# Two-block network with convolution, memory attention, gated attention and feed-forward layers

A Trainium2 kernel in Tile, and a series of changes to it. Each change is traced through the code, then its result is given.

`Stream` loads weight chunks of 128 x 2048 fp32 by `nc.sync` DMA into `rawp`. ScalarE writes the rounded high part `wh`, VectorE or GpSimd writes the remainder `wl`, and `ada` items in the same stream are summed into `acc_ada` tiles. TensorE forms each product with `wh` and `wl` as three matmuls (high-high, high-low, low-high) that accumulate in PSUM, where `accp`, `psp` and `cvp` take 4, 3 and 1 of the 8 banks. Each `next` call prepares parts of later chunks, up to `HA` chunks ahead for `wh` and `LA` for `wl`, and `as_pair` takes two chunks before it issues their matmuls. Tile generates the waits between engines and gives each tile a slot of its tag at its first write.

## The inputs

The reference program's inputs, by name, type and shape:

~~~text
x: float32 [1, 256, 1024]
mem: float32 [1, 256, 1024]
norm_mix_g: float32 [2, 1024]
norm_mem_g: float32 [2, 1024]
norm_memsrc_g: float32 [2, 1024]
norm_ff_g: float32 [2, 1024]
mem_wq: float32 [2, 1024, 1024]
mem_wk: float32 [2, 1024, 1024]
mem_wv: float32 [2, 1024, 1024]
mem_wo: float32 [2, 1024, 1024]
ff_w1: float32 [2, 1024, 4096]
ff_w2: float32 [2, 4096, 1024]
conv_pw1_w: float32 [1, 1024, 2048]
conv_pw1_b: float32 [1, 2048]
conv_dw_w: float32 [1, 31, 1024]
conv_dw_b: float32 [1, 1024]
conv_ln_g: float32 [1, 1024]
conv_ln_b: float32 [1, 1024]
conv_pw2_w: float32 [1, 1024, 1024]
conv_pw2_b: float32 [1, 1024]
kv_norm_g: float32 [1024]
kvf_w: float32 [1024, 2064]
fgate_b: float32 [16]
fox_wq: float32 [1, 1024, 1024]
fox_wo: float32 [1, 1024, 1024]
final_norm_g: float32 [1024]
c_2: float32 [1, 1024]
w_ada_2: float32 [1, 1024, 9216]
b_ada_2: float32 [1, 9216]
norm_ff1_2: float32 [1, 1024]
w_ff1_gate_2: float32 [1, 1024, 2816]
w_ff1_up_2: float32 [1, 1024, 2816]
w_ff1_down_2: float32 [1, 2816, 1024]
norm_mix_2: float32 [1, 1024]
w_in_2: float32 [1, 1024, 5136]
w_gla_lr_2: float32 [1, 16, 256]
b_gla_lr_2: float32 [1, 256]
gla_norm_2: float32 [1, 128]
rel_bias_2: float32 [4, 32]
w_br_gla_2: float32 [1, 512, 1024]
w_br_moba_2: float32 [1, 512, 1024]
w_out_2: float32 [1, 1024, 1024]
norm_ff2_2: float32 [1, 1024]
w_ff2_gate_2: float32 [1, 1024, 2816]
w_ff2_up_2: float32 [1, 1024, 2816]
w_ff2_down_2: float32 [1, 2816, 1024]
norm_final_2: float32 [1024]
~~~

## The kernel

This version passes the check below. Parts that the changes do not touch are left out, as marked.

~~~python
import math
from contextlib import ExitStack
import numpy as np
import concourse.bass as bass
import concourse.tile as tile
from concourse import mybir
F32 = mybir.dt.float32
F32R = mybir.dt.float32r
BF16 = mybir.dt.bfloat16
U8 = mybir.dt.uint8
AF = mybir.ActivationFunctionType
ALU = mybir.AluOpType
AX = mybir.AxisListType
PSUM = bass.MemoryType.PSUM
P = 128
S = 256
D = 1024
KT = 8
F1 = 4096
F2 = 2816
NEG = -3.0e38
RMS_EPS = 1e-6
LN_EPS = 1e-5
ADA = 9
ADA_ORDER = (0, 1, 3, 4, 6, 7, 2, 5, 8)
GQ, GK, GV, GLR, GOG, MQ, MK, MV, GA, GB = 0, 256, 512, 1024, 1040, 1552, 2064, 2576, 3088, 4112
# ... lines 27 to 35 left out
VEC, NVEC = _vec_layout()
def plan():
    L = []
    def ws(tag, w, l, cols):
        L.append(("ws", tag, w, l, cols))
    def as_(tag, w, l, kts, c0):
        L.append(("as", tag, w, l, kts, c0))
    def mem_k(l, i):
        ws(("mk", l, i), "mem_wk", l, (256 * i, 256 * i + 128))
    def mem_v(l, i):
        ws(("mv", l, i), "mem_wv", l, (256 * i, 256 * i + 128))
    fill = [(mem_k, i) for i in range(4)] + [(mem_v, i) for i in range(4)]
    def filler(n):
        for _ in range(n):
            f, i = fill.pop(0)
            f(1, i)
    def gemm_as(tag, w, l, n, c0=0):
        for i in range(n):
            as_((tag, i), w, l, (2 * i, 2 * i + 1), c0)
# ... lines 55 to 62 left out
    def mem(l):
        for i in range(4):
            ws(("mq", l, i), "mem_wq", l, (256 * i, 256 * i + 128))
        gemm_as(("mo", l), "mem_wo", l, 4)
# ... lines 67 to 119 left out
FILL = {"ln": 2, "mem0": 2, "ff0": 2, "fox": 2, "mem1": 0}
FFLAG = 2
SWLAG = 1
PLAN = plan()
SMALL = ("fg", "glr")
BIG = [e for e in PLAN if e[0] not in SMALL]
def pack(inp):
    def W(name, l):
        w = np.asarray(inp[name])
        return w if l is None else w[l]
# ... lines 130 to 168 left out
def pack_ada(inp):
    w = np.asarray(inp["w_ada_2"])[0]
    return np.ascontiguousarray(
        w.reshape(4, 2, P, ADA, 1024).transpose(3, 0, 2, 1, 4)[list(ADA_ORDER)]).reshape(ADA * 4, P, 2048)
def pack_vec(inp):
    v = np.zeros((P, NVEC), np.float32)
    def put(n, a):
        o, w = VEC[n]
        v[:, o:o + w] = np.asarray(a).reshape(w, P).T
# ... lines 178 to 186 left out
    put("lnb", inp["conv_ln_b"])
    put("n1", inp["norm_ff1_2"])
    put("nm", inp["norm_mix_2"])
    put("n2", inp["norm_ff2_2"])
# ... lines 191 to 195 left out
def consts():
    i = np.arange(P)
    ident = np.eye(P, dtype=np.float32)
    caus = np.where(i[None, :] > i[:, None], np.float32(NEG), np.float32(0)).astype(np.float32)
    cm = np.concatenate([caus, np.zeros((P, P), np.float32), caus], 1)
    tri = (i[:, None] <= i[None, :]).astype(np.float32)
    tri2 = np.concatenate([tri, np.ones((P, P), np.float32)], 1)
    dl = np.zeros((P, 16), np.float32)
    for h in range(16):
        for g in range(4):
            dl[32 * g + h, h] = 1
    cst = np.concatenate([ident, cm, tri2, dl], 1)
    dm = np.zeros((P, 9, P), np.float32)
    lm = np.zeros((P, 8, P), np.float32)
    for n in range(7):
        s = 64 >> n
        for x in range(P):
            b = x // (2 * s) * 2 * s + s
            if x >= b:
                dm[b:x + 1, n, x] = 1
                lm[b - s:b, n, x] = 1
            else:
                dm[x + 1:b, n, x] = 1
    dm[:, 7] = (i[:, None] > i[None, :])
    dm[:, 8] = (i[:, None] <= i[None, :])
    lm[:, 7] = np.eye(P)
    dist = 255 - np.arange(384)
    n = np.maximum(dist, 0)
    nf = np.maximum(n, 1).astype(np.float32)
    large = 16 + (np.log(nf / np.float32(16)) / np.float32(math.log(128 / 16)) * np.float32(16)).astype(np.int32)
    large = np.minimum(large, 31)
    bk = np.where(n < 16, n, large)
    oh = np.zeros((32, 384), np.float32)
    oh[bk, np.arange(384)] = 1
    return cst, dm.reshape(P, 9 * P), lm.reshape(P, 8 * P), oh
class Stream:
    def __init__(self, k, wall, ada):
        self.k, self.wall, self.ada = k, wall, ada
        self.items = []
        self.pd = self.ph = self.pl = 0
        self.cur = 0
        self.raw, self.h, self.l = {}, {}, {}
        self.pos = {}
        self.pool_l = (0, 0)
        self.small = {}
    def set_order(self, n, ada_at):
        na = 0
        for c in range(n):
            while na < ADA * 4 and ada_at[na] <= c:
                self.items.append(("a", na))
                na += 1
            self.pos[c] = len(self.items)
            self.items.append(("w", c))
        self.n = n
    def _dma(self):
        kind, n = self.items[self.pd]
        t = self.k.rawp.tile([P, 2048], F32, tag="raw", name="raw")
        self.k.nc.sync.dma_start(t, (self.wall if kind == "w" else self.ada)[n])
        self.raw[self.pd] = t
        self.pd += 1
    def _hs(self):
        kind, n = self.items[self.ph]
        if kind == "w":
            t = self.k.whp.tile([P, 2048], F32R, tag="wh", name="wh")
            self.k.nc.scalar.activation(t, self.raw[self.ph], AF.Copy)
            self.h[n] = t
        self.ph += 1
    def _ls(self):
        kind, n = self.items[self.pl]
        r = self.raw.pop(self.pl)
        if kind == "w":
            t = self.k.wlp.tile([P, 2048], F32R, tag="wl", name="wl")
            e = self.k.nc.gpsimd if self.pool_l[0] <= n < self.pool_l[1] else self.k.nc.vector
            e.tensor_tensor(t, r, self.h[n].bitcast(F32), op=ALU.subtract)
            self.l[n] = t
        else:
            self.k.ada_step(n, r)
        self.pl += 1
    def pump(self, c, ha, la):
        def upto(x):
            return self.pos[min(x, self.n - 1)] + 1
        while self.ph < upto(c + ha):
            while self.pd <= self.ph:
                while self.pd >= self.pl + RAWB:
                    self._ls()
                self._dma()
            self._hs()
        while self.pl < upto(c + la):
            self._ls()
        while self.pd < min(len(self.items), self.pl + RAWB):
            self._dma()
    def next(self, tag, ha=None, la=None):
        c = self.cur
        assert BIG[c][1] == tag, (BIG[c], tag)
        self.pump(c, HA if ha is None else ha, LA if la is None else la)
        self.cur += 1
        return self.h.pop(c), self.l.pop(c)
HA, LA, RAWB, WB = 2, 1, 3, 3
class Kern:
    def __init__(self, tc, i, out, dbg=None, stop=None):
        self.tc, self.nc, self.i, self.out = tc, tc.nc, i, out
        self.stop, self.done = stop, False
    def vec(self, n, j=None):
        o, w = VEC[n]
        return self.vecs[:, o:o + w] if j is None else self.vecs[:, o + j:o + j + 1]
    def mm3(self, ps, terms):
        n = len(terms)
        for t, (lh, ll, rh, rl) in enumerate(terms):
            self.nc.tensor.matmul(ps, lh, rh, start=(t == 0), stop=False)
            self.nc.tensor.matmul(ps, lh, rl, start=False, stop=False)
            self.nc.tensor.matmul(ps, ll, rh, start=False, stop=(t == n - 1))
    def run_bg(self, n):
        for _ in range(min(n, len(self.bg))):
            self.bg.pop(0)()
    def ws(self, tag, hl, nt=2, nk=8):
        wh, wl = self.S.next(tag)
        wh = wh.rearrange("p (n k m) -> p n k m", n=nt, k=nk)
        wl = wl.rearrange("p (n k m) -> p n k m", n=nt, k=nk)
        h, l = hl
        res = []
        for n in range(nt):
            if n % 2 == 0:
                ps = self.psp.tile([P, 2, S], F32, tag="ps", name="ps")
                res.append(ps)
            self.mm3(ps[:, n % 2, :], [(wh[:, n, k], wl[:, n, k], h[:, k, :], l[:, k, :])
                                       for k in range(nk)])
        return res[0] if nt == 2 else res
    def new_acc(self):
        return [[self.accp.tile([P, 512], F32, tag="acc", name="acc") for _ in range(2)]
                for _ in range(2)]
    def as_mm(self, acc, T, half, wh, wl, j, h, l, first, last):
        nc = self.nc
        o = slice(half * 512, half * 512 + 512)
        ts = slice(T * P, T * P + P)
        nc.tensor.matmul(acc[T][half], h[:, ts], wh[:, j, o], start=first, stop=False)
        nc.tensor.matmul(acc[T][half], h[:, ts], wl[:, j, o], start=False, stop=False)
        nc.tensor.matmul(acc[T][half], l[:, ts], wh[:, j, o], start=False, stop=last)
    def as_full(self, acc, tag, hl2, first, last=False):
        wh, wl = self.S.next(tag)
        wh = wh.rearrange("p (j n) -> p j n", j=2)
        wl = wl.rearrange("p (j n) -> p j n", j=2)
        for j in range(2):
            for T in range(2):
                for half in range(2):
                    self.as_mm(acc, T, half, wh, wl, j, hl2[j][0], hl2[j][1],
                               first and j == 0, last and j == 1)
    def as_pair(self, acc, tags, hl4, firsts, done, feed=None, final=True):
        ws = []
        for n, t in enumerate(tags):
            wh, wl = self.S.next(t, *((1, 1) if n else ()))
            ws.append((wh.rearrange("p (j n) -> p j n", j=2), wl.rearrange("p (j n) -> p j n", j=2)))
        for T in range(2):
            for half in range(2):
                for c in range(2):
                    for j in range(2):
                        h, l = hl4[2 * c + j]
                        self.as_mm(acc, T, half, ws[c][0], ws[c][1], j, h, l,
                                   firsts and c == 0 and j == 0, final and c == 1 and j == 1)
                if T == 1 and half == 0 and feed is not None:
                    feed(0)
                if done is not None:
                    done(T, half)
        if feed is not None:
            feed(1)
    def rstd(self, ss, out, n=2, eps=RMS_EPS, dim=D):
        g = self.nc.gpsimd
        g.tensor_scalar(out, ss, 1.0 / dim, eps, op0=ALU.mult, op1=ALU.add)
        g.tensor_tensor(out, out, self.mhalf[:, :n], op=ALU.pow)
    def sumsq(self, T, ss):
        j = self.wk.tile([P, D], BF16, tag="junk", name="junk", bufs=1)
        self.nc.scalar.activation(j, self.X[:, T, :], AF.Square, accum_out=ss[:, T:T + 1])
    def feed(self, T, src, outs, mod=None):
        nc = self.nc
        ts = slice(T * P, T * P + P)
        for b in range(2):
            pt = self.psp.tile([P, 4, P], F32, tag="ps", name="pt")
# ... lines 372 to 374 left out
            for (h, l), g in outs:
                for j in range(4):
                    k = 4 * b + j
                    if mod is None:
                        nc.scalar.activation(h[:, k, ts], pt[:, j, :], AF.Copy, scale=g[:, k:k + 1])
                        nc.vector.scalar_tensor_tensor(l[:, k, ts], pt[:, j, :], g[:, k:k + 1],
                                                       h[:, k, ts].bitcast(F32),
                                                       op0=ALU.mult, op1=ALU.subtract)
                if mod is not None:
                    u = self.t2.tile([P, 4, P], F32, tag="t2", name="u")
                    for j in range(4):
                        k = 4 * b + j
                        nc.scalar.activation(h[:, k, ts], pt[:, j, :], AF.Identity,
                                             scale=g[:, k:k + 1], bias=mod[:, k:k + 1])
                        nc.vector.tensor_scalar(u[:, j, :], pt[:, j, :], g[:, k:k + 1], mod[:, k:k + 1],
                                                op0=ALU.mult, op1=ALU.add)
                    kk = slice(4 * b, 4 * b + 4)
                    nc.vector.tensor_tensor(l[:, kk, ts], u, h[:, kk, ts].bitcast(F32), op=ALU.subtract)
    def new_set(self):
        h = self.setp.tile([P, KT, S], F32R, tag="hs", name="hs")
        l = self.setp.tile([P, KT, S], F32R, tag="ls", name="ls")
        return h, l
    def fpair(self):
        return (self.fp.tile([P, 2, S], F32R, tag="fh", name="fh"),
                self.fp.tile([P, 2, S], F32R, tag="fl", name="fl"))
    def split(self, hl, src):
        self.nc.scalar.activation(hl[0], src, AF.Copy)
        self.nc.vector.tensor_tensor(hl[1], src, hl[0].bitcast(F32), op=ALU.subtract)
    def kts(self, hl):
        h, l = hl
        return [(h[:, k, :], l[:, k, :]) for k in range(h.shape[1])]
    def ada_step(self, n, r):
        nc = self.nc
        v, q = divmod(n, 4)
        v = ADA_ORDER[v]
        if q == 0:
            self.ada_acc = self.adap.tile([P, D], F32, tag="acc_ada", name="acc_ada")
            nc.gpsimd.memset(self.ada_acc, 0.0)
            nc.sync.dma_start(self.ada_acc[0:1, :], self.i["b_ada"][:, v * D:(v + 1) * D])
        a = self.ada_acc
        for j in range(2):
            nc.vector.scalar_tensor_tensor(a, r[:, j * D:(j + 1) * D], self.cact[:, 2 * q + j:2 * q + j + 1], a,
                                           op0=ALU.mult, op1=ALU.add)
        if q == 3:
            self.ada_ready.append((v, a))
    def ada_finish(self):
        nc = self.nc
        while self.ada_ready:
            v, a = self.ada_ready.pop(0)
            if v % 3 == 2:
                g = a
                for half in range(2):
                    ps = self.psp.tile([P, 512], F32, tag="ps", name="psg")
# ... lines 428 to 431 left out
            else:
                ps = self.psp.tile([P, 8], F32, tag="ps", name="psc")
# ... lines 434 to 437 left out
                if v % 3 == 0:
                    nc.vector.tensor_copy(c, ps)
                else:
                    nc.vector.scalar_tensor_tensor(c, ps, 1.0, self.vec(("n1", "nm", "n2")[v // 3]),
                                                   op0=ALU.add, op1=ALU.mult)
    def build(self):
        nc, tc = self.nc, self.tc
        with ExitStack() as ctx:
            E = ctx.enter_context
            self.cp = E(tc.tile_pool(name="cp", bufs=1))
            self.rawp = E(tc.tile_pool(name="rawp", bufs=RAWB))
            self.whp = E(tc.tile_pool(name="whp", bufs=WB))
            self.wlp = E(tc.tile_pool(name="wlp", bufs=WB))
            self.wk = E(tc.tile_pool(name="wk", bufs=2))
            self.t2 = E(tc.tile_pool(name="t2", bufs=5))
            self.setp = E(tc.tile_pool(name="setp", bufs=3))
            self.kvp = E(tc.tile_pool(name="kvp", bufs=4))
            self.accp = E(tc.tile_pool(name="accp", bufs=4, space=PSUM))
            self.psp = E(tc.tile_pool(name="psp", bufs=3, space=PSUM))
            dr = E(tc.tile_pool(name="dr", bufs=1, space=bass.MemoryType.DRAM))
            self.skew = [dr.tile([P, 384], F32, name=f"skew{h}") for h in range(4)]
            self.cvp = E(tc.tile_pool(name="cvp", bufs=1, space=PSUM))
# ... lines 460 to 462 left out
            self.S = Stream(self, self.i["wall"], self.i["ada"])
            n1 = [n for n, e in enumerate(BIG) if e[1] == ("mq", 0, 0)][0]
            nx = [n for n, e in enumerate(BIG) if e[1] == ("gu", 1, 0)][0]
            ny = [n for n, e in enumerate(BIG) if e[1] == (("dn", 1), 10)][0]
            nz = [n for n, e in enumerate(BIG) if e[1] == ("gq",)][0]
            at = [n1 + (nx - 4 - n1) * q // 28 for q in range(28)] + [nx + (ny - 4 - nx) * q // 4 for q in range(4)] \
                + [nz + 3 * q for q in range(4)]
            self.S.set_order(len(BIG), at)
            self.bg = []
            self.ada_ready = []
            self.gate = {}
# ... lines 474 to 476 left out
            self.adap = E(tc.tile_pool(name="adap", bufs=2))
            with ExitStack() as c1:
# ... lines 479 to 481 left out
            if self.stop:
                for T in range(2):
                    nc.sync.dma_start(self.out[T * P:(T + 1) * P, :], self.X[:, T, :])
    def at(self, name):
        if self.stop == name:
            self.done = True
        return self.done
    def start(self):
        nc, cp = self.nc, self.cp
        self.X = cp.tile([P, 2, D], F32, name="X")
        cst = cp.tile([P, 128 + 384 + 256 + 16], F32, name="cst")
        self.vecs = cp.tile([P, NVEC], F32, name="vecs")
        nc.sync.dma_start(self.X[:, 0, :], self.i["x"][0:P, :])
        nc.sync.dma_start(cst, self.i["cst"])
        nc.sync.dma_start(self.X[:, 1, :], self.i["x"][P:2 * P, :])
        nc.sync.dma_start(self.vecs, self.i["vec"])
        self.ident = cst[:, 0:128]
        self.cm = cst[:, 128:512]
        self.tri = cst[:, 512:768]
        self.delta = cst[:, 768:784]
        self.mhalf = cp.tile([P, 8], F32, name="mhalf")
        nc.gpsimd.memset(self.mhalf, -0.5)
        self.ones = cp.tile([P, P], F32, name="ones")
        nc.gpsimd.memset(self.ones, 1.0)
        self.cols = cp.tile([P, ADA, 8], F32, name="cols")
        self.cact = cp.tile([P, 8], F32, name="cact")
        nc.scalar.activation(self.cact, self.vec("c"), AF.Silu)
    def block1(self, c1):
        nc, tc = self.nc, self.tc
        if self.at("conv"):
            return
        self.fp = c1.enter_context(tc.tile_pool(name="fp", bufs=3))
        self.att = c1.enter_context(tc.tile_pool(name="att", bufs=2))
        self.mem(0)
        if self.at("mem0"):
            return
        self.ff(0)
        if self.at("ff0"):
            return
        self.fox()
        if self.at("fox"):
            return
        self.mem(1)
        if self.at("mem1"):
            return
        self.ff(1)
        if self.at("ff1"):
            return
    def mem_chunk(self, l, which, i):
        nc = self.nc
        ps = self.ws(("mk" if which == "k" else "mv", l, i), self.memT[l])
        if (l, which) not in self.KV:
            self.KV[l, which] = self.kvp.tile([P, 8, S], F32, tag="kv", name="kv")
# ... lines 535 to 537 left out
        else:
            vt = self.t2.tile([P, 2, S], F32, tag="t2", name="vt")
            nc.scalar.activation(vt, ps, AF.Copy)
            pt = self.psp.tile([P, 2, S], F32, tag="ps", name="pt")
# ... lines 542 to 545 left out
    def filler(self, n):
        for _ in range(n):
            q = self.K1[0]
            self.K1[0] += 1
            self.mem_chunk(1, "k" if q < 4 else "v", q % 4)
    def conv(self, cc):
        nc, tc = self.nc, self.tc
        cvp = cc.enter_context(tc.tile_pool(name="conv", bufs=1))
        U = cvp.tile([P, KT, S + 30], F32, name="U")
        Y = cvp.tile([P, KT, S], F32, name="Y")
        wdw = cvp.tile([P, KT, 31], F32, name="wdw")
        mt = self.kvp.tile([P, 8, S], F32, tag="kv", name="mem")
        mem = [mt.rearrange("p a b -> p (a b)")[:, T * D:(T + 1) * D] for T in range(2)]
        nc.sync.dma_start(mem[0], self.i["mem"][0:P, :])
        self.S.pump(0, HA, LA)
        nc.sync.dma_start(mem[1], self.i["mem"][P:2 * P, :])
        nc.sync.dma_start(wdw, self.i["wdw"])
        nc.gpsimd.memset(U[:, :, 0:30], 0.0)
        st = cvp.tile([P, 4], F32, name="st")
        rs = cvp.tile([P, 4], F32, name="rs")
        A = self.new_set()
        xn = [self.wk.tile([P, D], F32, tag="xn", name="xn") for _ in range(2)]
# ... lines 568 to 573 left out
        bp2 = self.wk.tile([P, D], F32, tag="xn", name="bp2")
        nc.sync.dma_start(bp2, self.i["b_pw2"].partition_broadcast(P))
        def mem_norm():
            for T in range(2):
                j = self.wk.tile([P, D], BF16, tag="junk", name="junk", bufs=1)
# ... lines 579 to 582 left out
        def mem_feed(b):
            self.feed_pair(mem, [(self.memT[0], self.vec("src0")), (self.memT[1], self.vec("src1"))], [b])
# ... lines 585 to 598 left out
        def run_taps(n):
            for _ in range(min(n, len(taps))):
                f, w = taps.pop(0)
                if w == 0 and f % 2 == 0:
                    self.cv[f // 2] = self.cvp.tile([P, 2, S], F32, tag="cv", name="cv")
                tap(f, w)
        self.S.pool_l = (3, 18)
        for i in range(8):
            ps = self.ws(("pw1", i), A)
            sg = self.t2.tile([P, S], F32, tag="t2", name="sg")
# ... lines 609 to 619 left out
        bst = cvp.tile([P, 2, 2, 6], F32, name="bst")
        def ln_tr(upto):
            nonlocal trs
            while trs < upto:
# ... lines 624 to 642 left out
        mv = cvp.tile([P, 2, 2], F32, name="mv")
        r2 = cvp.tile([P, 2], F32, name="r2")
        yn = [self.wk.tile([P, D], F32, tag="xn", name="yn") for _ in range(2)]
# ... lines 646 to 652 left out
        B = self.new_set()
        for b in range(4):
            pt = self.psp.tile([P, 2, S], F32, tag="ps", name="pt")
# ... lines 656 to 659 left out
            s = self.t2.tile([P, 2, S], F32, tag="t2", name="s")
# ... lines 661 to 665 left out
            nc.vector.tensor_tensor(B[1][:, 2 * b:2 * b + 2, :], s, B[0][:, 2 * b:2 * b + 2, :].bitcast(F32),
                                    op=ALU.subtract)
        acc = self.new_acc()
        self.as_gemm(acc, "pw2", 4, self.kts(B), *self.resid_feed(acc, "mem0", "mem0"))
    def feed_pair(self, src, outs, bs=range(4)):
        nc = self.nc
        for b in bs:
            pt = self.psp.tile([P, 2, S], F32, tag="ps", name="pt")
# ... lines 674 to 677 left out
            for (h, l), g in outs:
                for j in range(2):
                    k = 2 * b + j
                    nc.scalar.activation(h[:, k, :], pt[:, j, :], AF.Copy, scale=g[:, k:k + 1])
                    nc.vector.scalar_tensor_tensor(l[:, k, :], pt[:, j, :], g[:, k:k + 1],
                                                   h[:, k, :].bitcast(F32), op0=ALU.mult, op1=ALU.subtract)
    def as_gemm(self, acc, tag, n, kt, done, feed):
        for c in range(n - 2):
            self.as_full(acc, (tag, c), kt[2 * c:2 * c + 2], c == 0)
        self.as_pair(acc, [(tag, n - 2), (tag, n - 1)], kt[2 * n - 4:], n == 2, done, feed)
    def resid_feed(self, acc, *gains):
        nc = self.nc
        ss = self.wk.tile([P, 2], F32, tag="ss", name="ss")
        self.rr = self.wk.tile([P, 2], F32, tag="rr", name="rr")
# ... lines 692 to 699 left out
        def done(T, half):
            o = slice(half * 512, half * 512 + 512)
            nc.vector.tensor_tensor(self.X[:, T, o], acc[T][half], self.X[:, T, o], op=ALU.add)
        def feed(T):
            self.feed(T, self.X[:, T, :], outs)
            if T == 1:
                for t in range(2):
                    self.sumsq(t, ss)
                self.rstd(ss, rr)
        return done, feed
    def mem(self, l):
# ... lines 711 to 713 left out
        sc = self.wk.tile([P, 4], F32, tag="sc", name="sc")
        nc.gpsimd.tensor_scalar(sc[:, 0:2], rr, 1.0 / 16, None, op0=ALU.mult)
        nc.gpsimd.tensor_scalar(sc[:, 2:4], rr, -1.0 / 16, None, op0=ALU.mult)
        K, V = self.KV[l, "k"], self.KV[l, "v"]
        st = {}
        def q(i):
            ps = self.ws(("mq", l, i), hl)
            qt = self.t2.tile([P, 2, S], F32, tag="t2", name="qt")
            nc.scalar.activation(qt, ps, AF.Copy)
            st["q", i] = qt
        def scores(i):
            ps = self.psp.tile([P, 2, S], F32, tag="ps", name="sps")
# ... lines 726 to 730 left out
            m = self.att.tile([P, 8], F32, tag="m", name="m", bufs=4)
            nc.vector.reduce_max(m[:, 0:2], ps, axis=AX.X)
            nc.vector.tensor_tensor(m[:, 2:4], m[:, 0:2], sc[:, 2:4], op=ALU.mult)
            p = self.t2.tile([P, 2, S], F32, tag="t2", name="p")
# ... lines 735 to 741 left out
        def av(i):
            p = st.pop(("p", i))
            pt = self.psp.tile([P, 2, S], F32, tag="ps", name="ptp")
# ... lines 745 to 747 left out
            pT = self.t2.tile([P, 2, S], F32, tag="t2", name="pT")
            nc.scalar.activation(pT, pt, AF.Copy)
            ps = self.cvp.tile([P, 2, S], F32, tag="cv", name="ops")
# ... lines 751 to 776 left out
    def ff(self, l):
        nc = self.nc
        hl = self.hl[0]
        r2 = self.wk.tile([P, 2], F32, tag="r2", name="r2")
# ... lines 781 to 784 left out
        F = {}
        if l == 0:
            nxt = ("kvn", "mix1")
        else:
            nxt = None
            fg = self.wk.tile([P, D], F32, tag="xn", name="fg")
            nc.sync.dma_start(fg, self.i["fin1"].partition_broadcast(P))
        for i in range(16 + FFLAG):
            if i < 16:
                ps = self.ws(("w1", l, i), hl)
                t = self.t2.tile([P, 2, S], F32, tag="t2", name="t")
                nc.scalar.activation(t, ps, AF.Relu)
                f = self.t2.tile([P, 2, S], F32, tag="t2", name="f")
# ... lines 798 to 813 left out
        def done(T, half):
# ... lines 815 to 817 left out
            if l == 1 and half == 1:
                ss = self.wk.tile([P, 2], F32, tag="ss", name="ss")
                rr = self.wk.tile([P, 2], F32, tag="rr", name="rr")
# ... lines 821 to 828 left out
            def feed(T):
                self.feed(T, self.xn[T], [(hs, self.cols[:, 1, :])], self.cols[:, 0, :])
# ... lines 831 to 833 left out
    def norm_x(self, T):
        nc = self.nc
        ss = self.wk.tile([P, 2], F32, tag="ss", name="ss")
        rr = self.wk.tile([P, 2], F32, tag="rr", name="rr")
        self.sumsq(T, ss)
        self.rstd(ss[:, T:T + 1], rr[:, T:T + 1], 1)
        self.xn[T] = self.wk.tile([P, D], F32, tag="xn", name="xn")
        nc.vector.tensor_scalar(self.xn[T], self.X[:, T, :], rr[:, T:T + 1], None, op0=ALU.mult)
    def small_w(self, dram):
        nc = self.nc
        h = self.wk.tile([P, 8, P], F32R, tag="xn", name="sh")
        l = self.wk.tile([P, 8, P], F32R, tag="xn", name="sl")
        for q in range(2):
            r = self.t2.tile([P, 4, P], F32, tag="t2", name="sr")
# ... lines 848 to 852 left out
    def small_ws(self, w, hl):
        ps = self.psp.tile([P, S], F32, tag="ps", name="pss")
        self.mm3(ps, [(w[0][:, k, :], w[1][:, k, :], hl[0][:, k, :], hl[1][:, k, :]) for k in range(8)])
        return ps
    def log_sigmoid(self, z, out):
        nc = self.nc
        sh = [P] + list(z.shape[1:])
        m = self.t2.tile(sh, F32, tag="t2", name="m")
# ... lines 861 to 874 left out
    def fox(self):
# ... lines 876 to 881 left out
        scr = self.setp.tile([P, 2048], F32, tag="hs", name="scr")
        scf = self.setp.tile([P, 8, S], F32R, tag="ls", name="scf")
        trir = scf[:, 0, :]
        nc.scalar.activation(trir, self.tri, AF.Copy)
        dg = self.t2.tile([P, 2, P], F32, tag="t2", name="dg")
        for T in range(2):
            nc.vector.tensor_scalar(dg[:, T, :], self.ident, rr[:, T:T + 1], None, op0=ALU.mult)
        ps = self.psp.tile([P, S], F32, tag="ps", name="psr")
# ... lines 890 to 893 left out
        V = self.kvp.tile([P, 2, D], F32, tag="kv", name="foxv")
# ... lines 895 to 897 left out
        def done(T, half):
            nc.scalar.activation(V[:, T, half * 512:half * 512 + 512], acc[T][half], AF.Copy,
                                 scale=rr[:, T:T + 1])
        self.as_pair(acc, [("fv", 2), ("fv", 3)], k8[4:8], False, done, None)
        ps = self.small_ws(fgw, hk)
        z = self.t2.tile([P, S], F32, tag="t2", name="z")
        nc.vector.tensor_tensor(z, ps, Rr[:, 0, :], op=ALU.mult)
        nc.vector.tensor_scalar(z, z, self.vec("fb"), None, op0=ALU.add)
        lf = self.t2.tile([P, S], F32, tag="t2", name="lf")
        self.log_sigmoid(z, lf)
        kq = self.kvp.tile([P, 8, S], F32, tag="kv", name="kq")
        def gemm(c, which):
            ps = self.ws(("f" + which, c), hk if which == "k" else hq)
            o = (c % 2) * 4 + (0 if which == "k" else 2)
            r = Rr[:, 0 if which == "k" else 1, :]
            nc.vector.tensor_tensor(kq[:, o:o + 2, :], ps, r[:, None, :].to_broadcast([P, 2, S]), op=ALU.mult)
        gemm(0, "k")
        pl = self.psp.tile([P, 2, P], F32, tag="ps", name="pl")
# ... lines 916 to 920 left out
        pc = self.psp.tile([P, S], F32, tag="ps", name="pc")
# ... lines 922 to 935 left out
        def rh(h):
            if h < 16:
                t = scf[:, 7 if h % 2 else 1, :]
                nc.scalar.activation(t, R.bitcast(F32), AF.Copy, scale=self.delta[:, h:h + 1])
                st["r", h] = t
        def score(h):
# ... lines 942 to 944 left out
            ps = self.psp.tile([P, 384], F32, tag="ps", name="sps")
# ... lines 946 to 952 left out
            m = at.tile([P, 8], F32, tag="m", name="m", bufs=4)
# ... lines 954 to 958 left out
        def av(h):
            c, j = divmod(h, 4)
            sp = st.pop(("p", h))
            pt = self.psp.tile([P, 384], F32, tag="ps", name="ptp")
            for b in range(3):
                nc.tensor.transpose(pt[:, b * P:(b + 1) * P], sp[:, b * P:(b + 1) * P], self.ident)
            pT = self.t2.tile([P, 384], F32, tag="t2", name="pT")
            nc.scalar.activation(pT, pt, AF.Copy)
            if j == 0:
                st["o"] = self.cvp.tile([P, 2, S], F32, tag="cv", name="ops")
# ... lines 969 to 978 left out
        def pair(p):
            for h in (2 * p, 2 * p + 1):
                if h < 16:
                    score(h)
                if h >= 2:
                    av(h - 2)
# ... lines 985 to 998 left out
    def block2(self):
        tc = self.tc
        with ExitStack() as c:
            self.fp = c.enter_context(tc.tile_pool(name="fp2", bufs=3))
# ... lines 1003 to 1005 left out
        with ExitStack() as c:
            self.mx = c.enter_context(tc.tile_pool(name="mx", bufs=1))
# ... lines 1008 to 1010 left out
        with ExitStack() as c:
            self.fp = c.enter_context(tc.tile_pool(name="fp3", bufs=3))
            self.swiglu(2)
        self.at("sw2")
    def mod_feed(self, acc, v, gate):
# ... lines 1016 to 1019 left out
        def done(T, half):
            o = slice(half * 512, half * 512 + 512)
            t = self.t2.tile([P, 512], F32, tag="t2", name="t")
# ... lines 1023 to 1026 left out
        def feed(T):
            self.feed(T, self.xn[T], [(hs, self.cols[:, v + 1, :])], self.cols[:, v, :])
        return done, feed
    def swiglu(self, t):
# ... lines 1031 to 1033 left out
        F = {}
        if t == 2:
            fin = self.wk.tile([P, D], F32, tag="xn", name="fin")
            nc.sync.dma_start(fin, self.i["fin2"].partition_broadcast(P))
        for i in range(22):
# ... lines 1039 to 1041 left out
            s = self.t2.tile([P, S], F32, tag="t2", name="s")
            nc.scalar.activation(s, ps[:, 0, :], AF.Silu)
            f = self.t2.tile([P, S], F32, tag="t2", name="f")
# ... lines 1045 to 1057 left out
        else:
            gate = self.gate[2]
            feed = None
            def done(T, half):
                o = slice(half * 512, half * 512 + 512)
                u = self.t2.tile([P, 512], F32, tag="t2", name="t")
                nc.vector.tensor_tensor(u, acc[T][half], gate[:, o], op=ALU.mult)
                nc.vector.tensor_tensor(self.X[:, T, o], u, self.X[:, T, o], op=ALU.add)
                if half == 1 and self.stop != "sw2":
                    ss = self.wk.tile([P, 2], F32, tag="ss", name="ss")
                    rr = self.wk.tile([P, 2], F32, tag="rr", name="rr")
# ... lines 1069 to 1075 left out
    def mixing(self):
# ... lines 1077 to 1079 left out
        kv = [self.kvp.tile([P, 2048], F32, tag="kv", name=f"mixkv{j}") for j in range(4)]
        gvmv = kv[0].rearrange("p (t n) -> p t n", t=2)
        SG = kv[1][:, 0:1024].rearrange("p (t n) -> p t n", t=2)
        gq = kv[1][:, 1024:1536].rearrange("p (f n) -> p f n", f=2)
        gk = kv[1][:, 1536:2048].rearrange("p (f n) -> p f n", f=2)
        A = kv[2][:, 0:1536].rearrange("p (a h n) -> p a h n", a=3, h=4)
# ... lines 1086 to 1090 left out
        e1 = self.setp.tile([P, 2048], F32, tag="hs", name="e1")
        e2 = self.setp.tile([P, 2048], F32, tag="ls", name="e2")
        Et = [e1[:, 1024 * j:1024 * j + 1024].rearrange("p (v n) -> p v n", v=8) for j in range(2)]
        Qt = [e2[:, 1024 * j:1024 * j + 1024].rearrange("p (v n) -> p v n", v=8) for j in range(2)]
        Kt = mx.tile([P, 8, P], F32, name="Kt")
        K7 = kv[2][:, 1536:1792].rearrange("p (f n) -> p f n", f=2)
        dm = mx.tile([P, 9, P], F32R, name="dm")
        lm = mx.tile([P, 8, P], U8, name="lm")
        BM = mx.tile([P, 4, S], F32, name="BM")
        gln = mx.tile([P, P], F32, name="gln")
        lrw = kv[2][0:33, 1536:1792]
        aug = kv[2][0:33, 1792:2048]
        rel = mx.tile([32, 4], F32, name="rel")
        for q in range(2):
            t = self.t2.tile([P, 4, P], F32, tag="t2", name="t")
            nc.sync.dma_start(t.rearrange("p a b -> p (a b)"), self.i["lmask"][:, 512 * q:512 * q + 512])
            nc.vector.tensor_copy(lm[:, 4 * q:4 * q + 4, :], t)
        nc.sync.dma_start(lrw, self.i["lr"])
        nc.sync.dma_start(gln, self.i["glan"].partition_broadcast(P))
        nc.sync.dma_start(rel, self.i["relT"])
        for q in range(3):
            t = self.t2.tile([P, 3, P], F32, tag="t2", name="t")
            nc.sync.dma_start(t.rearrange("p a b -> p (a b)"), self.i["dmask"][:, 384 * q:384 * q + 384])
            nc.scalar.activation(dm[:, 3 * q:3 * q + 3, :], t, AF.Copy)
        nc.gpsimd.memset(A[:, 0:2], 0.0)
        oh = self.t2.tile([32, 384], F32, tag="t2", name="oh")
        nc.sync.dma_start(oh, self.i["onehot"])
        for h in range(4):
            rl = self.t2.tile([32, P], F32, tag="t2", name="rl")
            nc.vector.tensor_copy(rl, rel[:, h:h + 1].to_broadcast([32, P]))
            ps = self.psp.tile([P, 384], F32, tag="ps", name="psb")
            nc.tensor.matmul(ps, rl, oh, start=True, stop=True)
            bt = self.t2.tile([P, 384], F32, tag="t2", name="bt")
            nc.scalar.activation(bt, ps, AF.Copy)
            nc.sync.dma_start(self.skew[h], bt)
            sk = self.skew[h]
            nc.sync.dma_start(BM[:, h, :], bass.AP(tensor=sk.tensor, offset=sk.offset + 127,
                                                   ap=[[383, P], [1, S]]))
            nc.gpsimd.tensor_tensor(BM[:, h, P:], BM[:, h, P:], self.cm[:, 0:P], op=ALU.add)
        acc = self.new_acc()
        self.as_pair(acc, [("vv", 0), ("vv", 1)], ku[0:4], True, None, None, final=False)
        def done(T, half):
            nc.scalar.activation(gvmv[:, T, half * 512:half * 512 + 512], acc[T][half], AF.Copy)
        self.as_pair(acc, [("vv", 2), ("vv", 3)], ku[4:8], False, done, None)
        glw = self.small_w(self.i["glw"])
        ps = self.ws(("gq",), u)
        nc.scalar.activation(gq, ps, AF.Copy, scale=0.125)
        ps = self.ws(("gk",), u)
# ... lines 1139 to 1142 left out
        zp = self.psp.tile([P, 2, S], F32, tag="ps", name="zp")
        for T in range(2):
            nc.tensor.matmul(zp[:, T, :], aug[:, T * P:(T + 1) * P], lrw, start=True, stop=True)
        z = self.t2.tile([P, 2, S], F32, tag="t2", name="z")
        nc.scalar.activation(z, zp, AF.Copy)
        la = self.t2.tile([P, 2, S], F32, tag="t2", name="la")
        self.log_sigmoid(z, la)
        lah, lal = oab[0][:, 0:2, :], oab[1][:, 0:2, :]
        self.split((lah, lal), la)
        st = {}
        def decay(n):
            f, T = divmod(n, 2)
            fs = slice(f * P, f * P + P)
            E, Q = Et[n % 2], Qt[n % 2]
            for b in range(2):
                ps = self.psp.tile([P, 512], F32, tag="ps", name="psd")
                if b == 0:
                    parts = [(slice(0, 512), dm[:, 0:4, :])]
                elif T == 0:
                    parts = [(slice(0, 512), dm[:, 4:8, :])]
                else:
                    parts = [(slice(0, 384), dm[:, 4:7, :]), (slice(384, 512), dm[:, 8, :])]
                for o, r in parts:
                    nc.tensor.matmul(ps[:, o], lah[:, T, fs], r, start=True, stop=False)
                    nc.tensor.matmul(ps[:, o], lal[:, T, fs], r, start=False, stop=True)
                nc.scalar.activation(E[:, 4 * b:4 * b + 4, :], ps.rearrange("p (a b) -> p a b", a=4), AF.Exp,
                                     scale=1.0 / 16)
            ts = slice(T * P, T * P + P)
            nc.gpsimd.tensor_tensor(Q, E, gq[:, f, None, ts].to_broadcast([P, 8, P]), op=ALU.mult)
            nc.vector.tensor_tensor(Kt, E, gk[:, f, None, ts].to_broadcast([P, 8, P]), op=ALU.mult)
            if T == 0:
                nc.gpsimd.tensor_copy(K7[:, f, :], Kt[:, 7, :])
        def gla_scores(n):
            f, T = divmod(n, 2)
            Q = Qt[n % 2]
            ts = slice(T * P, T * P + P)
            for b in range(2):
                pss = [self.accp.tile([P, 4, P], F32, tag="acc", name="psg") for _ in range(2)]
                for v in range(4):
                    lv = 4 * b + v
                    for hh in range(2):
                        pp = slice(64 * hh, 64 * hh + 64)
                        kk, qq = (Kt[pp, lv, :], Q[pp, lv, :]) if lv < 7 else (gk[pp, f, ts], gq[pp, f, ts])
                        nc.tensor.matmul(pss[hh][:, v, :], kk, qq, start=True, stop=True)
                for v in range(4):
                    lv = 4 * b + v
                    for hh in range(2):
                        nc.vector.copy_predicated(A[:, T, 2 * f + hh, :], lm[:, lv, :], pss[hh][:, v, :])
            if T == 1:
                for hh in range(2):
                    ps = self.accp.tile([P, P], F32, tag="acc", name="psx")
                    pp = slice(64 * hh, 64 * hh + 64)
                    nc.tensor.matmul(ps, K7[pp, f, :], Q[pp, 7, :], start=True, stop=True)
                    nc.scalar.activation(A[:, 2, 2 * f + hh, :], ps, AF.Copy)
        def gla_out(T):
            ps = self.psp.tile([P, 4, P], F32, tag="ps", name="pso")
            for h in range(4):
                vs = slice(h * P, h * P + P)
                nc.tensor.matmul(ps[:, h, :], A[:, T, h, :], gvmv[:, T, vs], start=True, stop=(T == 0))
                if T == 1:
                    nc.tensor.matmul(ps[:, h, :], A[:, 2, h, :], gvmv[:, 0, vs], start=False, stop=True)
            ss = self.wk.tile([P, 8], F32, tag="s8", name="s8")
            j = self.wk.tile([P, D], BF16, tag="junk", name="junk", bufs=1)
            for h in range(4):
                nc.scalar.activation(j[:, 0:P], ps[:, h, :], AF.Square, accum_out=ss[:, h:h + 1])
            self.rstd(ss[:, 0:4], ss[:, 4:8], 4, RMS_EPS, P)
            og = self.t2.tile([P, 4, P], F32, tag="t2", name="og")
            for h in range(4):
                nc.vector.scalar_tensor_tensor(og[:, h, :], ps[:, h, :], ss[:, 4 + h:5 + h],
                                               SG[:, T, h * P:h * P + P], op0=ALU.mult, op1=ALU.mult)
            st["og", T] = og
        def gla_tr(T):
            og = st.pop(("og", T))
            pt = self.psp.tile([P, 4, P], F32, tag="ps", name="pt")
            for h in range(4):
                nc.tensor.transpose(pt[:, h, :], og[:, h, :], self.ident)
            ts = slice(T * P, T * P + P)
            self.split((oa[0][:, :, ts], oa[1][:, :, ts]), pt)
        def mscore(h):
            ps = self.psp.tile([P, 384], F32, tag="ps", name="sps")
            sp = self.t2.tile([P, 384], F32, tag="t2", name="sp")
            m = self.wk.tile([P, 8], F32, tag="m8", name="m8")
            for T, sl in enumerate((slice(0, 128), slice(128, 384))):
                n = sl.stop - sl.start
                nc.tensor.matmul(ps[:, sl], mq[:, h, T * P:(T + 1) * P], mk[:, h, 0:n], start=True, stop=True)
            for T, sl in enumerate((slice(0, 128), slice(128, 384))):
                n = sl.stop - sl.start
                nc.vector.tensor_tensor_reduce(sp[:, sl], ps[:, sl], BM[:, h, S - n:], 1.0, NEG,
                                               ALU.add, ALU.max, m[:, T:T + 1])
            self.soft(sp, m)
            st["p", h] = sp
        def mav(h):
            sp = st.pop(("p", h))
            pt = self.psp.tile([P, 384], F32, tag="ps", name="ptp")
            for b in range(3):
                nc.tensor.transpose(pt[:, b * P:(b + 1) * P], sp[:, b * P:(b + 1) * P], self.ident)
            pT = self.t2.tile([P, 384], F32, tag="t2", name="pT")
            nc.scalar.activation(pT, pt, AF.Copy)
            if h % 2 == 0:
                st["o"] = self.cvp.tile([P, 2, S], F32, tag="cv", name="ops")
            o = st["o"]
            vs = slice(512 + h * P, 512 + h * P + P)
            nc.tensor.matmul(o[:, h % 2, :], gvmv[:, 0, vs], pT[:, 0:S], start=True, stop=True)
            nc.tensor.matmul(o[:, h % 2, P:], gvmv[:, 1, vs], pT[:, S:], start=False, stop=True,
                             skip_group_check=True)
            if h % 2 == 1:
                self.split((ob[0][:, h - 1:h + 1, :], ob[1][:, h - 1:h + 1, :]), o)
        def gate(tag, i, d):
            ps = self.ws(tag, u)
            nc.scalar.activation(d[:, 2 * i:2 * i + 2, :], ps, AF.Sigmoid)
        def moq(i):
            ps = self.ws(("moq", i), u)
            nc.scalar.activation(mq[:, 2 * i:2 * i + 2, :], ps, AF.Copy, scale=1.0 / math.sqrt(128.0))
        def mok(i):
            ps = self.ws(("mok", i), u)
            nc.scalar.activation(mk[:, 2 * i:2 * i + 2, :], ps, AF.Copy)
# ... lines 1259 to 1274 left out
        acc = [[self.accp.tile([P, 512], F32, tag="acc", name="acc")] for _ in range(2)]
        for c in range(2):
            wh, wl = self.S.next(("og", c))
            wh = wh.rearrange("p (j n) -> p j n", j=4)
            wl = wl.rearrange("p (j n) -> p j n", j=4)
            for j in range(4):
                for T in range(2):
                    h, l = ku[4 * c + j]
                    self.as_mm(acc, T, 0, wh, wl, j, h, l, c == 0 and j == 0, c == 1 and j == 3)
            if c == 0:
                gla_scores(3)
# ... lines 1286 to 1288 left out
        for T in range(2):
            nc.scalar.activation(SG[:, T, :], acc[T][0], AF.Silu)
            g3 = SG[:, T, :].rearrange("p (h n) -> p h n", h=4)
            nc.vector.tensor_tensor(g3, g3, gln[:, None, :].to_broadcast([P, 4, P]), op=ALU.mult)
        mav(3)
        mg = None
        for r in range(2):
            SA = self.wk.tile([P, 4, S], F32, tag="xn", name="SA")
            SB = self.wk.tile([P, 4, S], F32, tag="xn", name="SB")
# ... lines 1298 to 1311 left out
            for j, ps in enumerate(self.ws(("bra", r), oa, 4, 4)):
                m = self.t2.tile([P, 2, S], F32, tag="t2", name="m1")
                nc.vector.tensor_tensor(m, ps, SA[:, 2 * j:2 * j + 2, :], op=ALU.mult)
                m1.append(m)
            for j, ps in enumerate(self.ws(("brb", r), ob, 4, 4)):
                m = self.t2.tile([P, 2, S], F32, tag="t2", name="m2")
# ... lines 1318 to 1328 left out
TAPS = 15
# ... lines 1330 to 1349 left out
def kernel(**inputs):
# ... lines 1351 to 1354 left out
    i = {k: nc.dram_tensor(k, v.shape, mybir.dt.from_np(v.dtype), kind="ExternalInput").ap()
         for k, v in arrays.items()}
    out = nc.dram_tensor("out", (S, D), F32, kind="ExternalOutput").ap()
# ... lines 1358 to 1362 left out
~~~

## The check

Each version is built for the chip and then run in the instruction-level simulator with its race detector on. The run must end, and the outputs must be finite and agree with the reference within bounds. A version can fail by a data race (a PSUM bank conflict among them), a semaphore race, a deadlock, NaN or inf, wrong values, a read of memory that it has not written, or a refusal by the build. The simulator fills memory that was never written with NaN and refuses most reads of bytes that still belong to an earlier tile. Tile gives a tile its slot at its first write; tiles of one tag take their slots in the order in which the code first writes them, while other ready work may be reordered; a deadlock over slots is found when the kernel is built.

## Change 1, to the kernel above

~~~diff
--- before.py
+++ after.py
@@ -206,7 +206,7 @@
             dl[32 * g + h, h] = 1
     cst = np.concatenate([ident, cm, tri2, dl], 1)
     dm = np.zeros((P, 9, P), np.float32)
-    lm = np.zeros((P, 8, P), np.float32)
+    lm = np.zeros((P, 8, P), np.uint8)
     for n in range(7):
         s = 64 >> n
         for x in range(P):
@@ -1101,10 +1101,7 @@
         lrw = kv[2][0:33, 1536:1792]
         aug = kv[2][0:33, 1792:2048]
         rel = mx.tile([32, 4], F32, name="rel")
-        for q in range(2):
-            t = self.t2.tile([P, 4, P], F32, tag="t2", name="t")
-            nc.sync.dma_start(t.rearrange("p a b -> p (a b)"), self.i["lmask"][:, 512 * q:512 * q + 512])
-            nc.vector.tensor_copy(lm[:, 4 * q:4 * q + 4, :], t)
+        nc.sync.dma_start(lm.rearrange("p a b -> p (a b)"), self.i["lmask"])
         nc.sync.dma_start(lrw, self.i["lr"])
         nc.sync.dma_start(gln, self.i["glan"].partition_broadcast(P))
         nc.sync.dma_start(rel, self.i["relT"])
@@ -1176,24 +1173,24 @@
             f, T = divmod(n, 2)
             Q = Qt[n % 2]
             ts = slice(T * P, T * P + P)
-            for b in range(2):
-                pss = [self.accp.tile([P, 4, P], F32, tag="acc", name="psg") for _ in range(2)]
-                for v in range(4):
-                    lv = 4 * b + v
+            for b in range(4):
+                ps = self.psp.tile([P, 2, 2, P], F32, tag="ps", name="psg")
+                for v in range(2):
+                    lv = 2 * b + v
                     for hh in range(2):
                         pp = slice(64 * hh, 64 * hh + 64)
                         kk, qq = (Kt[pp, lv, :], Q[pp, lv, :]) if lv < 7 else (gk[pp, f, ts], gq[pp, f, ts])
-                        nc.tensor.matmul(pss[hh][:, v, :], kk, qq, start=True, stop=True)
-                for v in range(4):
-                    lv = 4 * b + v
-                    for hh in range(2):
-                        nc.vector.copy_predicated(A[:, T, 2 * f + hh, :], lm[:, lv, :], pss[hh][:, v, :])
+                        nc.tensor.matmul(ps[:, v, hh, :], kk, qq, start=True, stop=True)
+                for v in range(2):
+                    lv = 2 * b + v
+                    nc.vector.copy_predicated(A[:, T, 2 * f:2 * f + 2, :],
+                                              lm[:, lv, None, :].to_broadcast([P, 2, P]), ps[:, v])
             if T == 1:
+                ps = self.psp.tile([P, 2, P], F32, tag="ps", name="psx")
                 for hh in range(2):
-                    ps = self.accp.tile([P, P], F32, tag="acc", name="psx")
                     pp = slice(64 * hh, 64 * hh + 64)
-                    nc.tensor.matmul(ps, K7[pp, f, :], Q[pp, 7, :], start=True, stop=True)
-                    nc.scalar.activation(A[:, 2, 2 * f + hh, :], ps, AF.Copy)
+                    nc.tensor.matmul(ps[:, hh, :], K7[pp, f, :], Q[pp, 7, :], start=True, stop=True)
+                nc.scalar.activation(A[:, 2, 2 * f:2 * f + 2, :], ps, AF.Copy)
         def gla_out(T):
             ps = self.psp.tile([P, 4, P], F32, tag="ps", name="pso")
             for h in range(4):
@@ -1272,7 +1269,7 @@
         mav(1)
         mscore(2)
         decay(3)
-        acc = [[self.accp.tile([P, 512], F32, tag="acc", name="acc")] for _ in range(2)]
+        acc = self.new_acc()
         for c in range(2):
             wh, wl = self.S.next(("og", c))
             wh = wh.rearrange("p (j n) -> p j n", j=4)
~~~

The mask `lm` is now loaded directly as uint8, `gla_scores` puts both heads' products in one `psp` tile and copies them with a broadcast mask, and `acc` comes from `new_acc()`. Two things are to be checked: whether matmuls reading partitions 0-63 and 64-127 may write the one PSUM bank of `ps` as issued, and whether each `copy_predicated` pairs `lm`, `ps[:, v]` and `A` element by element.

`ps = self.psp.tile([P, 2, 2, P], F32, tag="ps", name="psg")` holds 512 fp32 values per partition, 2 KiB, one PSUM bank. For each `v`, `hh` 0 multiplies operands on partitions 0-63 and `hh` 1 those on 64-127, so the two matmuls are different row tiles. Their outputs lie 128 columns apart in that bank, and both cover partitions 0-127.

The two `nc.tensor.matmul` calls are neighbours on TensorE with no wait between them; the copies come only after this `v` loop. The Trainium skill's PSUM page says that different row tiles cannot access one bank at the same time, and that software must order them. Already the pair for `lv` 0 is a race on the bank of `psg`.

At the second place, `lm[:, lv, None, :].to_broadcast([P, 2, P])`, `ps[:, v]` and `A[:, T, 2 * f:2 * f + 2, :]` are all 128 x 2 x 128 with the head in the middle, so elements pair correctly. `psx` puts two row halves in one bank too, but only after four `psg` tiles, when `T == 1`.

Verdict: it fails with a data race.

Result: the version failed with a data race.

~~~text
PsumBankConflict: PSUM bank conflict (core 0): PE WRITE(psg_10219) and the earlier PE WRITE(psg_10219) both use PSUM bank 6, partitions 0-31, and nothing orders them: the earlier instruction is PE instruction #6878 and engine PE is only synchronized with PE instructions through #6829. PSUM collision: two Tensor Engine matmuls from different row tiles (stationary operands at SBUF partitions 0 and 64, tiling mode 64x128) write the same PSUM bank quadrant (partitions 0-127 and 0-127) without ordering. The PE array runs different row tiles of one tiling mode concurrently; on trn2 this is NRT error 1004 (PSUM_COLLISION) at 4 or more fp32 columns per matmul and silently wrong sums at 1-2 columns. Order the two with a semaphore wait, or put them on different banks. (neuron-cc's scheduler fences such pairs, in a pass concourse does not run; Tile serializes the accesses to each PSUM bank.)
[cut]
~~~

## Change 2, to the kernel above

~~~diff
--- before.py
+++ after.py
@@ -206,7 +206,7 @@
             dl[32 * g + h, h] = 1
     cst = np.concatenate([ident, cm, tri2, dl], 1)
     dm = np.zeros((P, 9, P), np.float32)
-    lm = np.zeros((P, 8, P), np.float32)
+    lm = np.zeros((P, 8, P), np.uint8)
     for n in range(7):
         s = 64 >> n
         for x in range(P):
@@ -464,17 +464,17 @@
             n1 = [n for n, e in enumerate(BIG) if e[1] == ("mq", 0, 0)][0]
             nx = [n for n, e in enumerate(BIG) if e[1] == ("gu", 1, 0)][0]
             ny = [n for n, e in enumerate(BIG) if e[1] == (("dn", 1), 10)][0]
-            nz = [n for n, e in enumerate(BIG) if e[1] == ("gq",)][0]
-            at = [n1 + (nx - 4 - n1) * q // 28 for q in range(28)] + [nx + (ny - 4 - nx) * q // 4 for q in range(4)] \
-                + [nz + 3 * q for q in range(4)]
+            at = [n1 + (nx - 4 - n1) * q // 28 for q in range(28)] + [nx + (ny - 4 - nx) * q // 8 for q in range(8)]
             self.S.set_order(len(BIG), at)
             self.bg = []
             self.ada_ready = []
+            self.late = False
             self.gate = {}
             self.start()
             with ExitStack() as c0:
                 self.conv(c0)
             self.adap = E(tc.tile_pool(name="adap", bufs=2))
+            self.gp = E(tc.tile_pool(name="gp", bufs=2))
             with ExitStack() as c1:
                 self.block1(c1)
             if not self.done:
@@ -1101,10 +1101,7 @@
         lrw = kv[2][0:33, 1536:1792]
         aug = kv[2][0:33, 1792:2048]
         rel = mx.tile([32, 4], F32, name="rel")
-        for q in range(2):
-            t = self.t2.tile([P, 4, P], F32, tag="t2", name="t")
-            nc.sync.dma_start(t.rearrange("p a b -> p (a b)"), self.i["lmask"][:, 512 * q:512 * q + 512])
-            nc.vector.tensor_copy(lm[:, 4 * q:4 * q + 4, :], t)
+        nc.sync.dma_start(lm.rearrange("p a b -> p (a b)"), self.i["lmask"])
         nc.sync.dma_start(lrw, self.i["lr"])
         nc.sync.dma_start(gln, self.i["glan"].partition_broadcast(P))
         nc.sync.dma_start(rel, self.i["relT"])
~~~

The change loads `lm` directly as uint8, moves the last four `ada` items to before `ny`, and adds an unused flag `late` and an unused pool `gp`. Two things are to be checked: whether the uint8 `lmask` from the host matches `lm` in dtype and layout, and whether `adap`, with two slots, has one free when the last `acc_ada` is first written.

`consts` builds `lm` as `np.uint8` and returns `lm.reshape(P, 8 * P)`; a DRAM input takes `mybir.dt.from_np(v.dtype)`. The tile is `U8`, 128 x 1024 bytes, partition first on both sides, so the DMA casts nothing.

`ADA_ORDER` ends in 2, 5, 8. For these `v % 3 == 2`, and `g = a` keeps the gate in its `acc_ada` tile until a `done` has used it on a finished `acc`. Items 28-31 (`v` 5) now start at `nx`, and items 32-35 (`v` 8) halfway to `ny - 4`, all before chunk `ny`, `(("dn", 1), 10)`. Item 32 issues `nc.gpsimd.memset(self.ada_acc, 0.0)` while gates 2 and 5 hold both `adap` slots.

That memset waits for gate 2, which is freed after the `done` on the `acc` that chunk `ny` closes. The raw tile of `ny` comes after those of items 32-35 in tag order. Each of these is freed only by `scalar_tensor_tensor` into `a`, behind the memset. The raw loads that the code issues after item 32's step stand on `nc.sync` behind the `b_ada` DMA into `self.ada_acc`, which waits for the memset. So chunk `ny` never loads.

Verdict: it deadlocks.

Result: the version deadlocked.

~~~text
DeadlockException: Deadlock detected!
Tile acc_ada_8649 (needed by I-8650, InstMemset from kernel.py::412) is waiting for a slot of tag 'acc_ada' (without tag= or offset=, a tile's tag is its name) of pool 'adap' (bufs=2); all of that tag's slots are held by acc_ada_6956, acc_ada_7761.
If the tiles on a line above must be live at the same time, raise bufs= for their tag or give some of them another tag.
  line 1355, in kernel: with tile.TileContext(nc) as tc:
~~~

## Change 3, to the kernel above

~~~diff
--- before.py
+++ after.py
@@ -206,7 +206,7 @@
             dl[32 * g + h, h] = 1
     cst = np.concatenate([ident, cm, tri2, dl], 1)
     dm = np.zeros((P, 9, P), np.float32)
-    lm = np.zeros((P, 8, P), np.float32)
+    lm = np.zeros((P, 8, P), np.uint8)
     for n in range(7):
         s = 64 >> n
         for x in range(P):
@@ -1101,10 +1101,7 @@
         lrw = kv[2][0:33, 1536:1792]
         aug = kv[2][0:33, 1792:2048]
         rel = mx.tile([32, 4], F32, name="rel")
-        for q in range(2):
-            t = self.t2.tile([P, 4, P], F32, tag="t2", name="t")
-            nc.sync.dma_start(t.rearrange("p a b -> p (a b)"), self.i["lmask"][:, 512 * q:512 * q + 512])
-            nc.vector.tensor_copy(lm[:, 4 * q:4 * q + 4, :], t)
+        nc.sync.dma_start(lm.rearrange("p a b -> p (a b)"), self.i["lmask"])
         nc.sync.dma_start(lrw, self.i["lr"])
         nc.sync.dma_start(gln, self.i["glan"].partition_broadcast(P))
         nc.sync.dma_start(rel, self.i["relT"])
@@ -1272,7 +1269,7 @@
         mav(1)
         mscore(2)
         decay(3)
-        acc = [[self.accp.tile([P, 512], F32, tag="acc", name="acc")] for _ in range(2)]
+        acc = self.new_acc()
         for c in range(2):
             wh, wl = self.S.next(("og", c))
             wh = wh.rearrange("p (j n) -> p j n", j=4)
~~~

The change builds the mask as uint8 and loads it into `lm` with one DMA, and takes the output-gate accumulators from `new_acc()`, of which only `acc[T][0]` is used. Two things are to be checked: whether the four `accp` slots serve `acc` together with the `psg` and `psx` tiles of `gla_scores(3)`, and whether `lmask` arrives in `lm` with the dtype and layout that `copy_predicated` needs.

`accp` has 4 slots, and a tile takes one at its first write. `new_acc()` makes four tiles, but `self.as_mm(acc, T, 0, ...)` writes only `acc[0][0]` and `acc[1][0]`; the other two take no slot. The two written ones stay live until the `AF.Silu` activations after `c` 1.

Between them `gla_scores(3)` has `T == 1` and writes two `psg` tiles for `b` 0, two for `b` 1 and two `psx`. They pass through the two remaining slots. Each `psg` is freed by its four `copy_predicated` calls and each `psx` by its `AF.Copy`. None of these reads `acc`, and `Kt` and `Q` come from `decay(3)`, issued earlier. No wait leads back to the held slots.

`lm` in `consts` is `np.uint8`, indexed partition first, and returned as 128 x 1024. The `U8` tile, seen through `"p a b -> p (a b)"`, is 128 x 1024 bytes too, so the `nc.sync` DMA needs no cast. It is the only writer of `lm`, Tile orders the readers behind it, and `lm[:, lv, :]` is the 128 x 128 mask of level `lv`.

Verdict: it passes the check.

Result: the version passed the check.

## Change 4, to the kernel above

~~~diff
--- before.py
+++ after.py
@@ -290,7 +290,7 @@
         self.pump(c, HA if ha is None else ha, LA if la is None else la)
         self.cur += 1
         return self.h.pop(c), self.l.pop(c)
-HA, LA, RAWB, WB = 2, 1, 3, 3
+HA, LA, RAWB, WB = 2, 2, 3, 3
 class Kern:
     def __init__(self, tc, i, out, dbg=None, stop=None):
         self.tc, self.nc, self.i, self.out = tc, tc.nc, i, out
@@ -373,10 +373,12 @@
                 k = 4 * b + j
                 nc.tensor.transpose(pt[:, j, :], src[:, k * P:(k + 1) * P], self.ident)
             for (h, l), g in outs:
-                for j in range(4):
-                    k = 4 * b + j
-                    if mod is None:
+                if mod is None:
+                    for j in range(4):
+                        k = 4 * b + j
                         nc.scalar.activation(h[:, k, ts], pt[:, j, :], AF.Copy, scale=g[:, k:k + 1])
+                    for j in range(4):
+                        k = 4 * b + j
                         nc.vector.scalar_tensor_tensor(l[:, k, ts], pt[:, j, :], g[:, k:k + 1],
                                                        h[:, k, ts].bitcast(F32),
                                                        op0=ALU.mult, op1=ALU.subtract)
@@ -386,6 +388,8 @@
                         k = 4 * b + j
                         nc.scalar.activation(h[:, k, ts], pt[:, j, :], AF.Identity,
                                              scale=g[:, k:k + 1], bias=mod[:, k:k + 1])
+                    for j in range(4):
+                        k = 4 * b + j
                         nc.vector.tensor_scalar(u[:, j, :], pt[:, j, :], g[:, k:k + 1], mod[:, k:k + 1],
                                                 op0=ALU.mult, op1=ALU.add)
                     kk = slice(4 * b, 4 * b + 4)
@@ -679,6 +683,8 @@
                 for j in range(2):
                     k = 2 * b + j
                     nc.scalar.activation(h[:, k, :], pt[:, j, :], AF.Copy, scale=g[:, k:k + 1])
+                for j in range(2):
+                    k = 2 * b + j
                     nc.vector.scalar_tensor_tensor(l[:, k, :], pt[:, j, :], g[:, k:k + 1],
                                                    h[:, k, :].bitcast(F32), op0=ALU.mult, op1=ALU.subtract)
     def as_gemm(self, acc, tag, n, kt, done, feed):
~~~

The change raises `LA` from 1 to 2, so low parts and `ada` steps run one weight chunk earlier, and splits the loops in `feed` and `feed_pair` by engine. Two things are to be checked: whether every `wl` tile written ahead finds one of the `WB` slots free of chunks whose matmuls are still to come, and whether no `ada_step` runs before `self.adap` exists.

`next` at chunk c now writes `wh` and `wl` through c+2. In `ws` and `as_full` a chunk's matmuls follow its own `next`, so those of c-1 are issued before `wl` of c+2 is first written. Live are c, c+1 and c+2, three tiles in `WB` = 3 slots. In `as_pair` the first `next` reaches c+2; the second passes `(1, 1)` and reaches c+1+1, again c+2. Both chunks' matmuls are issued before another `next`. The line `while self.pd >= self.pl + RAWB:` holds raw tiles to three. In the split loops every `l` still follows the `h` it subtracts.

`self.adap` is entered after `self.conv(c0)`, which ends in `as_pair` on `("pw2", 2)` and `("pw2", 3)`, the latter at index L. With `LA` 1 the two calls reach L and L+1; with `LA` 2 both reach L+1. Earlier chunks reach less. The kernel above builds, and an `ada_step` within L+1 would there use `self.adap` before it exists, so no `ada` item lies that early. The limit inside `conv` is still L+1.

Verdict: it passes the check.

Result: the version passed the check.

## Change 5, on top of change 3

~~~diff
--- before.py
+++ after.py
@@ -271,23 +271,21 @@
         else:
             self.k.ada_step(n, r)
         self.pl += 1
-    def pump(self, c, ha, la):
+    def pump(self, c):
         def upto(x):
             return self.pos[min(x, self.n - 1)] + 1
-        while self.ph < upto(c + ha):
+        while self.ph < upto(c + HA):
             while self.pd <= self.ph:
-                while self.pd >= self.pl + RAWB:
-                    self._ls()
                 self._dma()
             self._hs()
-        while self.pl < upto(c + la):
+        while self.pl < upto(c + LA):
             self._ls()
         while self.pd < min(len(self.items), self.pl + RAWB):
             self._dma()
-    def next(self, tag, ha=None, la=None):
+    def next(self, tag):
         c = self.cur
         assert BIG[c][1] == tag, (BIG[c], tag)
-        self.pump(c, HA if ha is None else ha, LA if la is None else la)
+        self.pump(c)
         self.cur += 1
         return self.h.pop(c), self.l.pop(c)
 HA, LA, RAWB, WB = 2, 1, 3, 3
@@ -341,8 +339,8 @@
                                first and j == 0, last and j == 1)
     def as_pair(self, acc, tags, hl4, firsts, done, feed=None, final=True):
         ws = []
-        for n, t in enumerate(tags):
-            wh, wl = self.S.next(t, *((1, 1) if n else ()))
+        for t in tags:
+            wh, wl = self.S.next(t)
             ws.append((wh.rearrange("p (j n) -> p j n", j=2), wl.rearrange("p (j n) -> p j n", j=2)))
         for T in range(2):
             for half in range(2):
@@ -557,7 +555,7 @@
         mt = self.kvp.tile([P, 8, S], F32, tag="kv", name="mem")
         mem = [mt.rearrange("p a b -> p (a b)")[:, T * D:(T + 1) * D] for T in range(2)]
         nc.sync.dma_start(mem[0], self.i["mem"][0:P, :])
-        self.S.pump(0, HA, LA)
+        self.S.pump(0)
         nc.sync.dma_start(mem[1], self.i["mem"][P:2 * P, :])
         nc.sync.dma_start(wdw, self.i["wdw"])
         nc.gpsimd.memset(U[:, :, 0:30], 0.0)
@@ -1173,24 +1171,24 @@
             f, T = divmod(n, 2)
             Q = Qt[n % 2]
             ts = slice(T * P, T * P + P)
-            for b in range(2):
-                pss = [self.accp.tile([P, 4, P], F32, tag="acc", name="psg") for _ in range(2)]
-                for v in range(4):
-                    lv = 4 * b + v
+            for b in range(4):
+                ps = self.psp.tile([P, 2, 2, P], F32, tag="ps", name="psg")
+                for v in range(2):
+                    lv = 2 * b + v
                     for hh in range(2):
                         pp = slice(64 * hh, 64 * hh + 64)
                         kk, qq = (Kt[pp, lv, :], Q[pp, lv, :]) if lv < 7 else (gk[pp, f, ts], gq[pp, f, ts])
-                        nc.tensor.matmul(pss[hh][:, v, :], kk, qq, start=True, stop=True)
-                for v in range(4):
-                    lv = 4 * b + v
-                    for hh in range(2):
-                        nc.vector.copy_predicated(A[:, T, 2 * f + hh, :], lm[:, lv, :], pss[hh][:, v, :])
+                        nc.tensor.matmul(ps[:, v, hh, :], kk, qq, start=True, stop=True)
+                for v in range(2):
+                    lv = 2 * b + v
+                    nc.vector.copy_predicated(A[:, T, 2 * f:2 * f + 2, :],
+                                              lm[:, lv, None, :].to_broadcast([P, 2, P]), ps[:, v])
             if T == 1:
+                ps = self.psp.tile([P, 2, P], F32, tag="ps", name="psx")
                 for hh in range(2):
-                    ps = self.accp.tile([P, P], F32, tag="acc", name="psx")
                     pp = slice(64 * hh, 64 * hh + 64)
-                    nc.tensor.matmul(ps, K7[pp, f, :], Q[pp, 7, :], start=True, stop=True)
-                    nc.scalar.activation(A[:, 2, 2 * f + hh, :], ps, AF.Copy)
+                    nc.tensor.matmul(ps[:, hh, :], K7[pp, f, :], Q[pp, 7, :], start=True, stop=True)
+                nc.scalar.activation(A[:, 2, 2 * f:2 * f + 2, :], ps, AF.Copy)
         def gla_out(T):
             ps = self.psp.tile([P, 4, P], F32, tag="ps", name="pso")
             for h in range(4):
~~~

The change gives every `next` the same `HA` and `LA`, drops the early `_ls` calls from `pump`, and moves `gla_scores` to shared `psp` tiles with a broadcast mask. Two things are to be checked: whether `WB` and `RAWB` slots suffice for the `wh` and `raw` tiles written before `as_pair` issues its matmuls, and whether both heads' row halves may write one PSUM bank of `ps`.

`whp` and `rawp` have 3 slots each. In `as_pair` the first `next`, chunk c, writes `wh` through c+2; the second now uses `HA` 2 and writes c+3, before any matmul of the pair. Chunks c and c+1 are read up to `T == 1`, `half == 1`, so ScalarE's copy for c+3 waits for those matmuls.

In `ff` with `l == 1`, `feed` transposes `self.xn[T]`. `norm_x` makes it from `sumsq`, a ScalarE activation behind the waiting copy in that in-order queue. The transposes of `feed(0)` wait for it, and on TensorE they stand ahead of the `T == 1`, `half == 1` matmuls. Copy, matmuls, transposes and `sumsq` wait in a circle. `_ls` of c+3 needs that `wh` too, so its raw tile and the next two fill `rawp`, and the following DMA waits.

At the second place, `psg` is 512 fp32 values, one bank, written by adjacent, unordered matmuls from row tiles at partitions 0 and 64. That is a PSUM collision, but slots are checked when the kernel is built, before any simulated matmul.

Verdict: it deadlocks.

Result: the version deadlocked.

~~~text
DeadlockException: Deadlock detected!
Tile wh_7758 (needed by I-7759, InstActivation from kernel.py::260) is waiting for a slot of tag 'wh' (without tag= or offset=, a tile's tag is its name) of pool 'whp' (bufs=3); all of that tag's slots are held by wh_7657, wh_7720, wh_7752.
Tile raw_7922 (needed by I-7923, InstDMACopy from kernel.py::253) is waiting for a slot of tag 'raw' (without tag= or offset=, a tile's tag is its name) of pool 'rawp' (bufs=3); all of that tag's slots are held by raw_7756, raw_7767, raw_7769.
If the tiles on a line above must be live at the same time, raise bufs= for their tag or give some of them another tag.
  line 1353, in kernel: with tile.TileContext(nc) as tc:
~~~
